# A change to a kernel

A Trainium2 kernel in Tile. Each change is traced through the code before it is run; then its result is given, and at the end why.

## The inputs

From the reference program:

~~~python
D_MODEL = 1024
BATCH = 1
SEQ = 512
DEPTH = 2
N_A = DEPTH // 2
N_B = DEPTH - N_A
CONV_WIDTH = 31
N_HEADS = 8
HEAD_DIM = 64
V_DIM = 2 * HEAD_DIM
QK_WIDTH = 2 * N_HEADS * HEAD_DIM
V_WIDTH = N_HEADS * V_DIM
N_BUCKETS = 32
MAX_DISTANCE = 128
Q_BLOCK = 128
N_EXPERTS = 16
N_GROUPS = 4
EXPERTS_PER_GROUP = N_EXPERTS // N_GROUPS
TOP_K = 2
D_EXPERT = 512
ALPHA = (2.0 * DEPTH) ** 0.25
BETA = (8.0 * DEPTH) ** -0.25
LN_EPS = 1e-5
kernel_name = "yoco_conformer_diffattn_grouped_moe"
_drawn_inputs = setup_inputs
def setup_inputs(seed: int = 0) -> dict:
    key = jax.random.key(seed)
    ks = jax.random.split(key, 32)
    nrm = jax.random.normal
    D, f32 = D_MODEL, jnp.float32
    w_kv_k = nrm(ks[9], (D, QK_WIDTH), f32) * D ** -0.5
    w_kv_v = nrm(ks[10], (D, V_WIDTH), f32) * D ** -0.5 * BETA
    return {
        "x": nrm(ks[0], (BATCH, SEQ, D), f32),
        "a_w_pw1": nrm(ks[1], (N_A, D, 2 * D), f32) * D ** -0.5,
        "a_b_pw1": 0.02 * nrm(ks[2], (N_A, 2 * D), f32),
        "a_w_dw": nrm(ks[3], (N_A, CONV_WIDTH, D), f32) * CONV_WIDTH ** -0.5,
        "a_b_dw": 0.02 * nrm(ks[4], (N_A, D), f32),
        "a_ln_g": 1.0 + 0.02 * nrm(ks[5], (N_A, D), f32),
        "a_ln_b": 0.02 * nrm(ks[6], (N_A, D), f32),
        "a_w_pw2": nrm(ks[7], (N_A, D, D), f32) * D ** -0.5 * BETA,
        "a_b_pw2": 0.02 * nrm(ks[8], (N_A, D), f32),
        "w_kv": jnp.concatenate([w_kv_k, w_kv_v], axis=1),
        "b_w_q": nrm(ks[11], (N_B, D, QK_WIDTH), f32) * D ** -0.5,
        "b_lambda": 0.1 * nrm(ks[12], (N_B, 4, HEAD_DIM), f32),
        "b_subln_g": 1.0 + 0.02 * nrm(ks[13], (N_B, V_DIM), f32),
        "b_w_o": nrm(ks[14], (N_B, V_WIDTH, D), f32) * V_WIDTH ** -0.5 * BETA,
        "rel_bias": 0.5 * nrm(ks[15], (N_BUCKETS, N_HEADS), f32),
        "ln_mix_g": 1.0 + 0.02 * nrm(ks[16], (DEPTH, D), f32),
        "ln_mix_b": 0.02 * nrm(ks[17], (DEPTH, D), f32),
        "ln_ffn_g": 1.0 + 0.02 * nrm(ks[18], (DEPTH, D), f32),
        "ln_ffn_b": 0.02 * nrm(ks[19], (DEPTH, D), f32),
        "router_w": nrm(ks[20], (D, N_EXPERTS), f32) * D ** -0.5,
        "router_bias": 0.01 * nrm(ks[21], (N_EXPERTS,), f32),
        "moe_w_gate": nrm(ks[22], (DEPTH, N_EXPERTS, D, D_EXPERT), f32) * D ** -0.5,
        "moe_w_up": nrm(ks[23], (DEPTH, N_EXPERTS, D, D_EXPERT), f32) * D ** -0.5,
        "moe_w_down": nrm(ks[24], (DEPTH, N_EXPERTS, D_EXPERT, D), f32) * D_EXPERT ** -0.5 * BETA,
    }
def setup_inputs(seed=0):
    import zlib
    import numpy as np
    out = dict(_drawn_inputs(seed))
    spreads = {}
    factors = {'a_b_pw1': 3.638, 'b_subln_g': 4.482}
    for name, (base, spread) in spreads.items():
        noise = np.random.default_rng([zlib.crc32(name.encode()), seed]).standard_normal(out[name].shape)
        drawn = base * np.exp(spread * noise) if base else spread * noise
        out[name] = __import__('jax').numpy.asarray(drawn.astype(out[name].dtype))
    for name, factor in factors.items():
        out[name] = (out[name] * factor).astype(out[name].dtype)
    return out
~~~

## The kernel

This version passes the check below. Parts that the changes do not touch are left out, as marked.

~~~python
import itertools
import math
from contextlib import ExitStack
import numpy as np
import concourse.bass as bass
import concourse.tile as tile
from concourse import mybir
from concourse._compat import with_exitstack
F32 = mybir.dt.float32
F32R = mybir.dt.float32r
F16 = mybir.dt.float16
I32 = mybir.dt.int32
# ... lines 13 to 15 left out
AX = mybir.AxisListType
PSUM = bass.MemoryType.PSUM
DRAM = bass.MemoryType.DRAM
P = 128
D = 1024
T = 512
NT = T // P
KC = D // P
TAPS = 31
HEADS = 8
E = 16
NG = 4
F = 512
EPS = 1e-5
ALPHA = 4.0 ** 0.25
# ... lines 31 to 37 stand in the diff
SEG_ORDER = (1, 4, 3, 0, 7, 5, 2, 6)
CV_BANKS = (4, 5, 6)
PE_BANKS = (0, 1, 2, 3)
STAT_BANKS = (2, 3, 7)
W1_LOW = 'VVGVGVVGVVVVVVVV'
HL_LOW = 'G'
W2_SLOT = (2, 3, 0, 1)
W2_LOW = 'VGGVGVGV'
LN_LOW = 'VVGGVVGG'
# ... lines 47 to 60 stand in the diff
    p = np.arange(P)
    c[:, C_ID:C_ID + P] = np.eye(P)
    c[:, C_TRI:C_TRI + P] = (p[:, None] < p[None, :])
    c[:, C_IOTA:C_IOTA + P] = p[None, :] + 1
    c[:, C_TID:C_TID + NT] = p[:, None] + P * np.arange(NT)[None, :]
    q = np.arange(4)
# ... lines 67 to 72 stand in the diff
    large = 16 + (np.log(nf / 16) / math.log(8.0) * 16).astype(np.int32)
    bucket = np.where(n < 16, n, np.minimum(large, 31))
    oh = np.zeros((33, L_REL), np.float32)
# ... lines 76 to 86 left out
    def add(self, eng, cost, fn, reads=(), writes=(), prio=0):
        i = len(self.todo)
        after = set()
# ... lines 90 to 126 left out
        self.tiles = tiles
# ... lines 128 to 139 left out
        self.buf, self.at = buf, 0
    def tile(self, shape):
        n = math.prod(shape[1:])
        v = self.buf[0:shape[0], self.at:self.at + n]
        self.at += n
        return v.rearrange("p (a b) -> p a b", b=shape[2]) if len(shape) == 3 else v
@with_exitstack
def trunk(ctx: ExitStack, tc, x, a_w_pw1, a_b_pw1, a_w_dw, a_b_dw, a_ln_g, a_ln_b, a_w_pw2, a_b_pw2,
# ... lines 148 to 151 left out
    V, A, G, S, PE = nc.vector, nc.scalar, nc.gpsimd, nc.sync, nc.tensor
    uid = [0]
    def nm(s):
        uid[0] += 1
        return f"{s}_{uid[0]}"
    cp = ctx.enter_context(tc.tile_pool(name="cp", bufs=1))
    ring = ctx.enter_context(tc.tile_pool(name="ring", bufs=1, reuse_waits="tile"))
# ... lines 159 to 167 left out
    dr = ctx.enter_context(tc.tile_pool(name="dr", bufs=1, space=DRAM))
    def pbank(tag, shape):
        p, n = psum[tag]
        return p.tile(shape, F32, tag=tag, name=nm(tag), bufs=n)
    def bank(shape):
        return pbank("mm", shape)
    def tbank(shape):
        return pbank("tp", shape)
    psum_plan(all=8)
    nxt, under_way = {}, []
# ... lines 178 to 183 left out
        return pool.tile(shape, F32, tag=tag, name=nm("raw"), bufs=n)
    def load(src, shape, raw=None):
        raw = place(shape) if raw is None else raw
        to = [(raw[:, i], part) for i, part in enumerate(src)] if isinstance(src, (list, tuple)) else [(raw, src)]
# ... lines 188 to 195 left out
    def parts(raw, first=V):
# ... lines 197 to 199 left out
        hi, lo = (ring.tile(list(src.shape), F32R, tag=t, name=nm(t), bufs=4) for t in ("hi", "lo"))
        split(hi, lo, src, low)
        return hi, lo
    def slots(pool):
# ... lines 204 to 209 left out
    def split(hi, lo, src, low=V):
# ... lines 211 to 213 left out
        PE.matmul(acc, sh, mh, start=first, stop=False)
        PE.matmul(acc, sh, ml, start=False, stop=False)
        return PE.matmul(acc, sl, mh, start=False, stop=last).ins
    xs = [dr.tile([T, D], F32, name=f"xs{i}") for i in range(2)]
# ... lines 218 to 220 left out
    ident = cp.tile([P, P], F32, name="ident")
    A.dma_start(ident, cst[:, C_ID:C_ID + P])
    cs = cp.tile([P, C_W - C_TID], F32, name="cs")
    G.dma_start(cs, cst[:, C_TID:C_W])
# ... lines 225 to 231 stand in the diff
    V.memset(ones, 1.0)
    zero = cp.tile([P, 1], F32, name="zero")
    V.memset(zero, 0.0)
    ones16 = cp.tile([P, P], F16, name="ones16")
# ... lines 236 to 238 left out
    with tc.tile_pool(name="wide0", bufs=1, reuse_waits="tile", side="right") as ip:
# ... lines 240 to 244 left out
    V.tensor_scalar(tidp, tid, 1.0, None, op0=ALU.add)
# ... lines 246 to 248 left out
    def piece_in(w, h):
        return w.rearrange("(h p j) f -> h p j f", h=2, j=4)[h]
    def transpose_tokens(dsts, src):
        for h in range(2):
            v, pt = channels(src, h), tbank([P, 4, P])
# ... lines 254 to 257 left out
    def negated_logits(l, dst, pl, mv, rs):
        _, gains, shifts = rterms[l]
        V.scalar_tensor_tensor(dst, gains, mv[:, 0:1], pl, op0=ALU.mult, op1=ALU.subtract)
        V.scalar_tensor_tensor(dst, dst, rs[:, 0:1], shifts, op0=ALU.mult, op1=ALU.subtract)
    def t4(name, shape, dt=F32):
        return cp.tile(shape, dt, tag=name, name=nm(name))
    def load_sigmoid(after):
# ... lines 265 to 273 stand in the diff
        def dve(cost, fn, reads=()):
            plan.add("DVE", cost, fn, reads, [rk])
        def ranks(rank, key, n):
            full = [P, n, 4, 4]
            before = R["before"][:, 0:n]
            plan.add("DVE", .06 + n / 60, lambda: V.tensor_tensor(
                before, key[:, :, None, :].to_broadcast(full), key[:, :, :, None].to_broadcast(full),
                op=ALU.subtract), [], [rk, "before"])
            plan.add("DVE", .06 + n / 60, lambda: V.tensor_tensor(
                before, before, tie4[:, None].to_broadcast(full), op=ALU.is_gt), [], [rk, "before"])
            plan.add("DVE", .06 + n / 60, lambda: V.tensor_reduce(rank, before, axis=AX.X, op=ALU.add),
                     ["before"], [rk])
# ... lines 286 to 296 left out
        done, pc = R["done"], R["pc"][:, :, 0:E]
# ... lines 298 to 304 left out
        dve(.08, lambda: V.scalar_tensor_tensor(pos[:, b], pc[:, b], 1.0, msk[:, b], op0=ALU.add, op1=ALU.mult),
            [("pc", b)])
        if last:
            def total():
# ... lines 309 to 315 stand in the diff
        V.tensor_scalar(pad, ips, 0.0, 4096.0, op0=ALU.is_equal, op1=ALU.mult)
        V.scalar_tensor_tensor(ix, ips, -1.0, pad, op0=ALU.add, op1=ALU.add)
    def select_tasks(plan, b, R, z, zk, banks, late):
        k = R.setdefault("picked", 0)
        R["picked"] += 1
        plan.add("DVE", .2, lambda: V.tensor_tensor(
            late["oh0"][:, b], iota1, R["pos"][:, b, 0:1].to_broadcast([P, P]), op=ALU.is_equal),
            [("route", b), "late"], [("oh", b), ("aT", 0)])
# ... lines 324 to 332 left out
        plan.add("DVE", .2, lambda: V.tensor_tensor(
            late["oh1"][:, b], iota1, R["pos"][:, b, 1:2].to_broadcast([P, P]), op=ALU.is_equal),
            [("route", b), "late"], [("oh1", b), ("aT", 1), "rel"])
        if k == NT - 1:
            ips = R["pc"][:, NT, E:E + 1]
# ... lines 338 to 340 left out
            plan.add("PE", .2, find, [("oh1", c) for c in range(NT)], [("pc", "ips")], 0)
            R["ix1"] = t4("ix1", [P, 1], I32)
            plan.add("DVE", .2, lambda: rows_of(R["ix1"], t4("pad1", [P, 1]), ips), [("pc", "ips")], ["ix1"])
            for h in range(2):
# ... lines 345 to 357 stand in the diff
        for k in (1, 2):
            V.tensor_tensor(g, g, gp[:, :, :, k - 1], op=ALU.subtract)
# ... lines 360 to 418 stand in the diff
            V.scalar_tensor_tensor(y[1][:, n], accs[n], R["last"][:, NT:NT + 1], y[0][:, n].bitcast(F32), op0=ALU.mult,
                                   op1=ALU.subtract)
            if not n:
                for b in range(NT):
                    V.tensor_scalar(to[:, b], iota1, R["last"][:, b:b + 1], None, op0=ALU.is_equal)
    def last_added(plan, b, src, dst, dk, banks, y, to, on_pe=False):
# ... lines 425 to 433 left out
                plan.add("DVE", .6, lambda c=c, bank_=bank_: V.tensor_tensor(dst[:, c], src[:, c], bank_, op=ALU.add),
                         [bkey], dk[n], 0)
    def norm_tasks(plan, b, r, hks, how, gains, gkeys, then=None, summed=None):
        add = plan.add
# ... lines 438 to 452 left out
            add("DVE", .07, lambda: V.scalar_tensor_tensor(nr, mv[:, 0:1], -1.0, rs, op0=ALU.mult, op1=ALU.mult),
                [mk, rk], [("nr", b)])
        for n, rv in enumerate(halves):
            c = slice(512 * n, 512 * (n + 1))
            if how[n] == "F":
                add("DVE", .66, lambda rv=rv, c=c, n=n: V.scalar_tensor_tensor(
                    rv, src[n], mv[:, 0:1], gains[0][:, c], op0=ALU.subtract, op1=ALU.mult),
                    [mk, *gkeys[:1], *sks[n]], hks[n])
                add("DVE", .66, lambda rv=rv, c=c: V.scalar_tensor_tensor(
                    rv, rv, rs, gains[1][:, c], op0=ALU.mult, op1=ALU.add), [rk, *gkeys[1:]], hks[n])
            else:
                add("ACT", .71, lambda rv=rv, n=n: A.activation(rv, src[n], AF.Identity, scale=rs[:, 0:1],
                                                                bias=nr[:, 0:1]), [rk, ("nr", b), *sks[n]], hks[n])
                for k, (e, op) in enumerate(zip(how[n], (ALU.mult, ALU.add))):
                    name, eng, cost = dict(V=("DVE", V, .6), G=("POOL", G, 1.2))[e]
                    add(name, cost, lambda rv=rv, c=c, k=k, eng=eng, op=op: eng.tensor_tensor(
                        rv, rv, gains[k][:, c], op=op), gkeys[k:k + 1], hks[n], NORM_PRIO)
            if then:
# ... lines 471 to 477 stand in the diff
            ways.append([*order[2:4], order[-1], *order[4:], *order[:2]])
            st.callback(ways.pop)
            xg_bufs = {}
            def onehot(pcol, n=1):
                oh = mp.tile([P, NT, P], F16, tag="oh", name=nm("oh"), bufs=3)
                full = [P, NT, n, P // n]
                nxt["hot"] = V.tensor_tensor(oh.rearrange("p b (n s) -> p b n s", n=n),
                                             iota1[:, None, None, 0:P // n].to_broadcast(full),
                                             pcol[:, :, :, None].to_broadcast(full), op=ALU.is_equal).ins
                return oh
            def slot_rows(ips, n, tag="ix", bufs=8):
                pad = mp.tile([P, 4], F32, tag="pad", name=nm("pad"))
# ... lines 490 to 501 stand in the diff
                t = mp.tile([P, 4], F32, tag="sgt", name=nm("sgt"))
                V.tensor_scalar(t[:, :n], gps[:, :, 2], 2.0 ** -24, None, op0=ALU.mult)
                V.scalar_tensor_tensor(t[:, :n], gps[:, :, 1], 2.0 ** -12, t[:, :n], op0=ALU.mult, op1=ALU.add)
                V.tensor_tensor(sg[:, :n], t[:, :n], gps[:, :, 0], op=ALU.add)
                return sg
            def gather(ixcol, i):
                if i % 2 not in xg_bufs:
                    xg_bufs[i % 2] = mp.tile([P, D], F32, name=f"xg{i}_{l}", bufs=1)
                    G.memset(xg_bufs[i % 2], 0.0)
                xg = xg_bufs[i % 2]
                G.indirect_dma_start(out=xg, out_offset=None, in_=xsrc[:, :],
                                     in_offset=bass.IndirectOffsetOnAxis(ap=ixcol, axis=0),
                                     bounds_check=T - 1, oob_is_err=False)
                return xg
            def half_view(t):
                return t[:, :].rearrange("t (h c) -> (t h) c", h=2)
            def gather_halves(ixcol, i):
                xg = xg_bufs[i % 2]
                G.indirect_dma_start(out=xg[:, 0:512], out_offset=None, in_=half_view(xsrc),
                                     in_offset=bass.IndirectOffsetOnAxis(ap=ixcol, axis=0),
                                     bounds_check=2 * T - 1, oob_is_err=False)
                return xg
            def new_xt():
                return [mp.tile([P, KC, P], F32R, tag=t, name=nm(t)) for t in ("xgh", "xgl")]
            def transposed(xg, to=None):
                xh, xl = to or new_xt()
                transpose_tokens(lambda h, pt: split(xh[:, 4 * h:4 * h + 4], xl[:, 4 * h:4 * h + 4], pt), xg)
                return xh, xl
# ... lines 530 to 536 left out
            def halves_out(w, third=V):
                raws = w if isinstance(w, list) else loads_out(w)
                return [parts(r.rearrange("p a b -> p (a b)").rearrange("p (j d) -> p j d", j=2), third if h else V)
                        for h, r in enumerate(raws)]
# ... lines 541 to 550 left out
            def gated(w, xT, between=None, sg=None):
                g = project(*xT, halves_in(w), between)
                if sg is None:
                    sg = mp.tile([P, F], F32, tag="sg", name=nm("sg"), bufs=1)
                A.activation(sg, g, AF.Silu)
                return sg
            def product(w, xT, sg):
                u = project(*xT, halves_in(w))
                V.tensor_tensor(sg, sg, u, op=ALU.mult)
                return sg
            def turned(hh):
                hT = mp.tile([P, 4, P], F32R, tag="hTh", name=nm("hTh"), bufs=1)
                hL = mp.tile([P, 4, P], F32R, tag="hTl", name=nm("hTl"), bufs=1)
                hv = hh.rearrange("t (p j) -> t j p", j=4)
                pt = tbank([P, 4, P])
                for j in range(4):
                    PE.transpose(pt[:, j], hv[:, j], ident)
                split(hT, hL, pt)
                return hT, hL
            def new_y():
                return mp.tile([P, D], F32, tag="y", name=nm("y"), bufs=Y_BUFS)
            def expert_out(wd, hT, hL, ixcol, gcol, y=None, third=V):
                wdp = halves_out(wd, third)
                y = new_y() if y is None else y
                accs = product_out(wdp, hT, hL)
                for n in range(2):
                    A.activation(y[:, n * 512:(n + 1) * 512], accs[n], AF.Copy, scale=gcol)
                G.indirect_dma_start(out=ydst[:, :], out_offset=bass.IndirectOffsetOnAxis(ap=ixcol, axis=0),
                                     in_=y, in_offset=None, bounds_check=T - 1, oob_is_err=False,
                                     compute_op=ALU.add)
            def product_out(wdp, hT, hL):
                accs = [bank([P, 512]) for _ in range(2)]
                for h in range(2):
                    for j in range(2):
                        wh, wl = wdp[h][j]
                        k = 2 * h + j
                        for n in range(2):
                            c = slice(n * 512, (n + 1) * 512)
                            mm3(accs[n], hT[:, k], hL[:, k], wh[:, 0, c], wl[:, 0, c], k == 0, k == 3)
                return accs
            rows, gate = {}, {}
            def find_rows(es, ohs):
                ips = tbank([P, len(es)])
                for k, e in enumerate(es):
                    if e not in ohs:
                        ohs[e] = onehot(R["pos"][:, :, e:e + 1])
                    for b in range(NT):
                        PE.matmul(ips[:, k:k + 1], ohs[e][:, b], tidp[:, b:b + 1], start=(b == 0), stop=(b == NT - 1))
                t = slot_rows(ips, len(es))
                for k, e in enumerate(es):
                    rows[e] = t[:, k:k + 1]
            def find(es, ohs):
                fps = tbank([P, len(es), 4])
                for k, e in enumerate(es):
# ... lines 605 to 613 stand in the diff
                        for b in range(NT):
                            V.tensor_scalar(R["last"][:, b:b + 1], fps[:, k, 3:4], -float(P * b), None, op0=ALU.add)
                    gate[e] = t[:, k:k + 1]
                    rows.setdefault(e, ix[:, k:k + 1])
            xT, ohs = {}, {}
            def extra_block(j):
                def t(name, shape, dt=F32):
                    return mp.tile(shape, dt, tag=name, name=nm(name), bufs=1)
                nb = R["nb"]
                pre3 = mp.tile([P, NT, P], F16, tag="oh", name=nm("pre3"), bufs=3)
# ... lines 624 to 627 left out
                pre = t("pre", [P, E])
# ... lines 629 to 631 left out
                s1 = t("ovs1", [P, E])
                V.tensor_scalar(s1, pre, float(j), None, op0=ALU.is_le)
                hot = t("ovhot", [P, E])
                V.scalar_tensor_tensor(hot, pin, float(j), s1, op0=ALU.is_gt, op1=ALU.mult)
                ev = t("ovev", [P, 1])
                V.tensor_tensor(s1, hot, R["pi"], op=ALU.mult)
                V.tensor_reduce(ev, s1, axis=AX.X, op=ALU.add)
# ... lines 639 to 645 stand in the diff
                off = t("ovoff", [P, 1])
                V.tensor_reduce(off, s1, axis=AX.X, op=ALU.add)
                hot_b = hot[:, None, :].to_broadcast([P, NT, E])
                w3 = t("ovw3", [P, NT, E])
                pj = t("ovpj", [P, NT, 1])
                V.tensor_tensor(w3, R["pos"], hot_b, op=ALU.mult)
# ... lines 652 to 656 left out
                    V.tensor_tensor(w3, R["gp"][:, :, :, k], hot_b, op=ALU.mult)
                    V.tensor_reduce(gj32[:, :, k:k + 1], w3, axis=AX.X, op=ALU.add)
                V.tensor_copy(gj, gj32)
                oh = onehot(pj, 2)
                ips = tbank([P, 1])
                gps = tbank([P, 1, 3])
                for b in range(NT):
# ... lines 664 to 708 stand in the diff
                    blk = extra_block(j)
                    for k, w in enumerate(weights_of(blk["er"])):
                        v = w.rearrange("(p j) d -> p j d", j=4)
                        for i, raw in enumerate(kept[k]):
                            A.dma_start(raw, v[:, 2 * i:2 * (i + 1)] if k == 2 else piece_in(w, i))
# ... lines 714 to 780 stand in the diff
                        run_block(dict(ix=rows["mid"], sg=gate["mid"], xg=ahd["mid"]), kept)
                        run_extra(0)
                    under_way.clear()
            return accs
    def split_tasks(plan, hi, lo, src, n, hk, lk, sk, low="V", prio=0, lprio=None, after=None):
# ... lines 786 to 794 left out
    def rows_out(plan, l, b, z, zk, acc, turned, logit, rx, norm, last=False):
        add = plan.add
        zs = [slice(512 * n, 512 * (n + 1)) for n in range(2)]
        for n in range(2):
            add("DVE", .6, lambda n=n: V.scalar_tensor_tensor(
                z[:, zs[n]], z[:, zs[n]], ALPHA, acc[n][0], op0=ALU.mult, op1=ALU.add), [acc[n][1]], [(zk, n)])
        for n in range(2):
            pt, pk = turned[n]
# ... lines 803 to 828 left out
                add("DVE", .07, lambda: V.scalar_tensor_tensor(
                    norm["nr"], norm["mv", b][:, 0:1], -1.0, norm["rs", b], op0=ALU.mult, op1=ALU.mult), [nk], ["nr"])
# ... lines 831 to 838 left out
                add("DVE", .66, lambda zv=zv, n=n, k=k, at=at, op=op: V.scalar_tensor_tensor(
                    zv(), zv(), at()[:, 0:1], norm[k][:, zs[n]], op0=op, op1=ALU.mult if k == "g" else ALU.add),
                    [nk, "ln_" + k], [(zk, n)], 1)
        for to, prio in ((xs[l], 0), (ys[l], 2)):
# ... lines 843 to 856 left out
                        pieces[i].append([ring.tile([P, 2, 512], F32R, tag=t, name=nm(t), bufs=4) for t in ("hi", "lo")])
# ... lines 858 to 873 left out
    ma = ma_stack.enter_context(tc.tile_pool(name="m0a", bufs=1, reuse_waits="tile"))
# ... lines 875 to 879 left out
    hh = [ma.tile([P, T + TAPS - 1], F32R, name=nm("hh")) for _ in range(2)]
    hl = [ma.tile([P, T + TAPS - 1], F32R, name=nm("hl")) for _ in range(2)]
    prod = [ma.tile([P, T], F32, name=nm("prod")) for _ in range(3)]
# ... lines 883 to 900 left out
    plan = Plan()
    add = plan.add
# ... lines 903 to 959 left out
        add("DVE", .1, lambda: V.tensor_copy(vt, bk[7][:, 0:41]), [("bk", 7)], ["vt"], 1)
# ... lines 961 to 967 left out
            add("DVE", .2, lambda u=u, pt=pt: V.tensor_copy(wT[:, 4 * u:4 * u + 4, 0:TAPS], pt[:, :, 0:TAPS]),
                [("bk", 7)], [("wT", u)], 1)
# ... lines 970 to 1028 left out
            add("DVE", .67, lambda c=c, na=na: V.scalar_tensor_tensor(
                h[:, c, TAPS - 1:], bk[na], vt[:, c:c + 1], sig, op0=ALU.add, op1=ALU.mult),
                [("bk", na), "sig"], [("h", c)])
# ... lines 1032 to 1038 left out
                add("DVE", .1, lambda: V.tensor_copy(gc, bk[7][:, 320:352]), [("bk", 7)] + slab_in, ["gc"], 2)
# ... lines 1040 to 1049 left out
                add("DVE", .1, lambda: V.tensor_copy(sums, pw), [("bk", 7)], ["sums"], 9)
# ... lines 1051 to 1073 left out
        at, w = None, 0
# ... lines 1075 to 1116 left out
                        add("DVE", .72, lambda v=v, dst=dst: V.tensor_scalar(
                            dst, h[:, c, v:v + T], wT[:, c, v:v + 1], bias, op0=ALU.mult, op1=ALU.add),
                            hk + wk + ["vt"], [dk], prio)
                    else:
                        src = y[c] if at[0] == "y" else bk[at[1]]
                        add("DVE", .663, lambda v=v, dst=dst, src=src: V.scalar_tensor_tensor(
                            dst, h[:, c, v:v + T], wT[:, c, v:v + 1], src, op0=ALU.mult, op1=ALU.add),
                            hk + wk + [at], [dk], prio)
# ... lines 1125 to 1177 left out
    def change():
        ma_stack.close()
        mb = mb_stack.enter_context(tc.tile_pool(name="m0b", bufs=1, reuse_waits="tile"))
        more0[0] = (sm0.enter_context(raw_pool("right")), "a", 2)
        late.update(g=mb.tile([P, D], F32, name="g0"), b=mb.tile([P, D], F32, name="b0"))
        late.update({("rx", i): mb.tile([P, KC, P], F32, name=nm("rxT")) for i in range(2)})
        late["oh0"] = mb.tile([P, NT, P], F32, name=nm("oh0"))
        late["rel"] = mb.tile([33, HEADS], F32, name="rel")
        late["rh"] = mb.tile([P, 2, L_REL], F32, name="rh")
        late["oh1"] = late["rh"][:, 0, 0:256].bitcast(F16).rearrange("p (a b) -> p a b", b=P)
# ... lines 1188 to 1288 left out
    cb = cst_.enter_context(tc.tile_pool(name="cmb0", bufs=1, reuse_waits="tile"))
# ... lines 1290 to 1364 left out
    def change():
# ... lines 1366 to 1369 left out
        at = ats.enter_context(tc.tile_pool(name="m1a", bufs=1, reuse_waits="tile"))
# ... lines 1371 to 1640 left out
~~~

## The check

Each version is built for the chip and then run in the instruction-level simulator with its race detector on. The run must end, and the outputs must be finite and agree with the reference within bounds. A version can fail by a data race, a semaphore race, a deadlock, NaN or inf, wrong values, a read of memory that it has not written, or a refusal by the build. The simulator fills memory that was never written with NaN and refuses most reads of bytes that still belong to an earlier tile. Tile gives a tile its slot at its first write; tiles of one tag take their slots in the order in which the code first writes them, while other ready work may be reordered; a deadlock over slots is found when the kernel is built. The race detector takes semaphore waits and drains, with what follows from them, as order. Queue order serves between TensorE's matmuls and transposes, except in the row-tile case below; on another engine it does not order a compute instruction's write after an earlier compute instruction's read, whatever the distance. It also counts as data races, when nothing orders them, two engines on one PSUM bank and 32-partition quadrant, reads included; two matmuls from different row tiles of one tiling mode into one bank and quadrant; and two Pool instructions in which different Q7 cores both read or both write the same 16 partitions, the cores being counted from each operand's start partition. A wait on an engine's compute instruction covers its earlier compute instructions. Most reads of SBUF or PSUM bytes last written under another tensor's name are refused, padding included.

## Change 1, to the kernel above

~~~diff
--- before.py
+++ after.py
@@ -31,7 +31,7 @@
 LAM0 = 0.8 - 0.6 * math.exp(-0.3 * 1)
 BIG = 1.0e30
 MAX_EXTRA = 12
-FIRST = ((0, 0), (1, 0), (0, 1), (2, 0), (1, 1), (0, 2), (2, 1), (1, 2), (0, 3))
+FIRST = ((0, 0), (1, 0), (0, 1), (2, 0), (1, 1), (0, 2), (2, 1), (1, 2), (2, 2))
 RAW = 4
 W_LOW = "VV" * 16
 SEGS = {0: 'G31', 1: 'V31', 2: 'G31', 3: 'V31', 4: 'P31', 5: 'V31', 6: 'P24 V7', 7: 'V31'}
@@ -47,14 +47,19 @@
 PRI = {'x': 3, 'w1': 0, 'diag': 2, 'prod': 0, 'add': 4, 'turn': 3, 'w2': 6, 'bp2': 8, 'gw': 3, 'conv': 5, 'tiny': 2, 'hh': 1}
 LN_PARTS = ((3, 6, 2), (0, 4), (7, 1, 5))
 FIRST_NORM = ("F", "F", "F", "GG", "VV", "GV", "F", "GG")
-MID = 12
+STATIC = 3
+SMALL = range(8, 14)
+MID = 14
+BY_RANK = (14, 3, 4, 5, 6, 7, 15, 8, 9, 10, 11, 12, 13)
+CAP = [64 if i in SMALL else P for i in range(E)]
 NORM_PRIO = 1
 Y_BUFS = 1
 IN_FLIGHT = 3
 LAST = ("GG", "GG", "F", "F", "GG", "VV", "F", "F")
 C_ID, C_TRI, C_IOTA, C_TID, C_TIE, C_EXP = 0, 128, 256, 384, 388, 404
 C_HALF = 420
-C_W = 421
+C_KROW, C_CAP, C_THR, C_KCOL, C_ECOL, C_ORD = 421, 437, 453, 460, 461, 462
+C_W = 494
 L_REL = 384
 def shape_constants():
     c = np.zeros((P, C_W), np.float32)
@@ -67,6 +72,17 @@
     c[:, C_TIE:C_TIE + 16] = np.where(q[None, :] < q[:, None], -2.0 ** -126, 0.0).reshape(1, -1)
     c[:, C_EXP:C_EXP + E] = np.arange(E)[None, :]
     c[:, C_HALF] = (p >= 64) - 2.0
+    e = np.arange(E)
+    c[:, C_KROW:C_KROW + E] = np.where(e < STATIC, -1e5, -e)
+    c[:, C_CAP:C_CAP + E] = CAP
+    c[:, C_THR:C_THR + 7] = 64 * np.arange(7)
+    c[:, C_KCOL] = np.where(p % E < STATIC, 1e6, -(p % E))
+    c[:, C_ECOL] = p % E
+    for q in range(2 * E):
+        for i in range(E):
+            v = (0 if i == q % E else 99) if q % E < STATIC else 99 if i < STATIC else BY_RANK.index(i)
+            c[q, C_ORD + E * (q // E) + i] = v
+            c[q, C_ORD + E * (1 - q // E) + i] = 99
     rel = 255 - np.arange(L_REL)
     n = np.maximum(rel, 0)
     nf = np.maximum(n, 1).astype(np.float32)
@@ -225,7 +241,8 @@
     tid = cs[:, 0:NT]
     tie4 = cs[:, C_TIE - C_TID:C_TIE - C_TID + 16].rearrange("p (a b) -> p a b", a=4)
     eidx = cs[:, C_EXP - C_TID:C_EXP - C_TID + E]
-    halfm2 = cs[:, C_HALF - C_TID:C_HALF - C_TID + 1]
+    halfm2, krow, caps, thr, kcol, ecol, ordt = (cs[:, a - C_TID:a - C_TID + n] for a, n in (
+        (C_HALF, 1), (C_KROW, E), (C_CAP, E), (C_THR, 7), (C_KCOL, 1), (C_ECOL, 1), (C_ORD, 2 * E)))
     mhalf = cp.tile([P, 8], F32, name="mhalf")
     V.memset(mhalf, -0.5)
     ones = cp.tile([P, P], F32, name="ones")
@@ -265,9 +282,11 @@
         A.activation(cp.tile([P, 1], F32, tag="sgl", name=nm("sgl")), after, AF.Sigmoid)
     def route_tasks(plan, b, R, room):
         if not R:
-            R.update({k: t4(k, [P, NT, E]) for k in ("aff", "sel", "o1", "pos")}, msk=t4("msk", [P, NT, E], F16),
+            pg = t4("pg", [P, NT, 2, E])
+            R.update({k: t4(k, [P, NT, E]) for k in ("aff", "sel", "o1")}, msk=t4("msk", [P, NT, E], F16),
+                     pg=pg, pos=pg[:, :, 0],
                      rank=t4("rank", [P, NT, NG, 4]), gs=t4("gs", [P, NT, NG]), gr=t4("grank", [P, NT, NG]),
-                     before=t4("before", [P, NG, 4, 4]), cnt=t4("cnt", [P, E]), pc=room)
+                     before=t4("before", [P, NG, 4, 4]), cnt=t4("cnt", [P, 2, E]), pc=room)
         aff, sel, o1, pos, msk, rank, gs, gr = (R[k] for k in ("aff", "sel", "o1", "pos", "msk", "rank", "gs", "gr"))
         g4 = lambda t: t[:, b].rearrange("p (g e) -> p g e", g=NG)
         rk = ("route", b)
@@ -309,7 +328,7 @@
                 for c in range(NT):
                     PE.matmul(pc[:, NT], ones16, msk[:, c], start=(c == 0), stop=(c == NT - 1))
             plan.add("PE", .2, total, [("route", c) for c in done], [("pc", NT)], 1)
-            plan.add("DVE", .07, lambda: V.tensor_copy(R["cnt"], pc[:, NT]), [("pc", NT)], ["cnt"], 2)
+            plan.add("DVE", .07, lambda: V.tensor_copy(R["cnt"], pc[:, NT, None, :].to_broadcast([P, 2, E])), [("pc", NT)], ["cnt"], 2)
             plan.add("ACT", 1.3, lambda: A.activation(cp.tile([P, 1], F32, tag="sgl", name=nm("sgl")), aff[:, b, 0:1],
                                                       AF.Silu), [rk], ["table"], 3)
     def rows_of(ix, pad, ips):
@@ -345,13 +364,43 @@
                 ks = slice(4 * h, 4 * h + 4)
                 split_tasks(plan, *(Later(lambda i=i, ks=ks: R["xT0"][:, i, ks]) for i in range(2)), banks[h][0], 512,
                             ("xT0", 0, h), ("xT0", 1, h), [banks[h][1], "xT0"])
-    def route_gates(R):
-        g, m1 = R["o1"], t4("gm1", [P, NT, 1])
+    def arrange(R, bank, room, pool):
+        def t(name, shape, dt=F32):
+            return pool.tile(shape, dt, tag=name, name=nm(name), bufs=1)
+        g, m1, pg, n = R["o1"], t4("gm1", [P, NT, 1]), R["pg"], 2 * E
         V.tensor_tensor(g, R["aff"], R["msk"], op=ALU.mult)
         V.tensor_reduce(m1, g, axis=AX.X, op=ALU.add)
         V.reciprocal(m1, m1)
         V.tensor_scalar(m1, m1, 1.0 / ALPHA, None, op0=ALU.mult)
-        V.tensor_tensor(g, g, m1.to_broadcast([P, NT, E]), op=ALU.mult)
+        V.tensor_tensor(pg[:, :, 1], g, m1.to_broadcast([P, NT, E]), op=ALU.mult)
+        pb, pt = bank([P, 512]), bank([P, NT, P])
+        PE.matmul(pb[0:n, 160:161], R["cnt"].rearrange("p a e -> p (a e)"), ident[:, 0:1], start=True, stop=True)
+        for b in range(NT):
+            PE.transpose(pt[0:n, b], pg[:, b].rearrange("p a e -> p (a e)"), ident)
+        pgT = room[0:n, 0:512].rearrange("p (b t) -> p b t", b=NT)
+        A.activation(pgT, pt[0:n], AF.Copy)
+        kr, hot = (R[k].rearrange("p a b c -> p (a b c)")[0:n, 0:m] for k, m in (("before", E), ("rank", n)))
+        kc, rank = t("kc", [n, 2]), t("krk", [n, 1])
+        V.scalar_tensor_tensor(kr, R["cnt"][0:n, 0], 16.0, krow[0:n], op0=ALU.mult, op1=ALU.add)
+        V.tensor_copy(kc[:, 1:2], pb[0:n, 160:161])
+        V.scalar_tensor_tensor(kc[:, 0:1], kc[:, 1:2], 16.0, kcol[0:n], op0=ALU.mult, op1=ALU.add)
+        V.tensor_scalar(kr, kr, kc[:, 0:1], None, op0=ALU.is_gt)
+        V.tensor_reduce(rank, kr, axis=AX.X, op=ALU.add)
+        V.tensor_scalar(hot, ordt[0:n], rank[:, 0:1], None, op0=ALU.is_equal)
+        PE.matmul(pb[:, 128:144], ecol[0:E].to_broadcast([E, P]), hot[0:E, 0:E], start=True, stop=True)
+        for b in range(NT):
+            PE.matmul(pb[:, n * b:n * (b + 1)], pgT[:, b], hot, start=True, stop=True)
+        PE.matmul(pb[:, 144:160], kc[0:E, 1:2].to_broadcast([E, P]), hot[0:E, 0:E], start=True, stop=True)
+        pii, pi = t4("pii", [P, E], I32), t4("pi", [P, E])
+        V.tensor_copy(pii, pb[:, 128:144])
+        slots, gates = R["sel"], R["aff"]
+        for k, to in enumerate((slots, gates)):
+            A.activation(to, pb[:, 0:n * NT].rearrange("p (b a e) -> p b a e", a=2, e=E)[:, :, k], AF.Copy)
+        V.tensor_copy(pi, pb[:, 128:144])
+        R.update(pos=slots, gates=gates, pi=pi, pii=pii, over=t("ovr", [P, E]))
+        V.tensor_tensor(R["over"], pb[:, 144:160], caps, op=ALU.subtract)
+    def gate_parts(R):
+        g = R["gates"]
         gp = t4("gp", [P, NT, E, 4], F16)
         V.tensor_copy(gp[:, :, :, 3], tidp[:, :, None].to_broadcast([P, NT, E]))
         V.tensor_copy(gp[:, :, :, 0], g)
@@ -360,59 +409,22 @@
             V.tensor_scalar(g, g, 4096.0, None, op0=ALU.mult)
             V.tensor_copy(gp[:, :, :, k], g)
         R["gp"] = gp
-        cnt = R["cnt"]
-        nb = t4("nb", [P, E])
-        nb2 = t4("nb2", [P, E])
-        V.tensor_scalar(nb, cnt, float(P), None, op0=ALU.is_gt)
-        for k in range(1, 6):
-            V.tensor_scalar(nb2, cnt, float(P + 64 * k), None, op0=ALU.is_gt)
-            V.tensor_tensor(nb, nb, nb2, op=ALU.add)
-        R["nb"] = nb
-    def bring_forward(R, pool):
+    def beyond_first(R, pool):
         def t(name, shape, dt=F32):
             return pool.tile(shape, dt, tag=name, name=nm(name), bufs=1)
-        nb, n = R["nb"], E - MID
-        over, sc, hot, h1, stay, pi = (t(k, [P, E]) for k in ("bfo", "bfs", "bfh", "bf1", "bfn", "bfp"))
-        mx, has, at = t("bfx", [P, 1]), t("bfa", [P, 1]), slice(MID, MID + 1)
-        V.tensor_scalar(sc, eidx, MID - .5, None, op0=ALU.is_gt)
-        V.scalar_tensor_tensor(over, nb, 0.0, sc, op0=ALU.is_gt, op1=ALU.mult)
-        V.tensor_scalar(sc, eidx, -1.0, float(E), op0=ALU.mult, op1=ALU.add)
-        V.tensor_tensor(sc, sc, over, op=ALU.mult)
-        V.tensor_reduce(mx, sc, axis=AX.X, op=ALU.max)
-        V.scalar_tensor_tensor(hot, sc, mx[:, 0:1], over, op0=ALU.is_equal, op1=ALU.mult)
-        V.tensor_scalar(has, mx, 0.0, None, op0=ALU.is_gt)
-        V.tensor_copy(h1, hot)
-        V.scalar_tensor_tensor(h1[:, at], hot[:, at], 1.0, has, op0=ALU.add, op1=ALU.subtract)
-        V.tensor_scalar(stay, hot, -1.0, 1.0, op0=ALU.mult, op1=ALU.add)
-        def change(a, k, tag):
-            rest = list(a.shape[3:])
-            full = [P, k, n] + rest
-            m = lambda v: (v[:, None, MID:E, None] if rest else v[:, None, MID:E]).to_broadcast(full)
-            old, new = t(tag + "o", [P, k, 1] + rest, a.dtype), t(tag + "n", [P, k, 1] + rest)
-            prod = pool.tile([P, NT, P], F16, tag="oh", name=nm("prod"), bufs=3).rearrange("p a b -> p (a b)")
-            prod = prod.bitcast(F32)[:, 0:math.prod(full[1:])]
-            prod = prod.rearrange("p (b e k) -> p b e k", b=k, e=n) if rest else prod.rearrange("p (b e) -> p b e", b=k)
-            G.tensor_copy(old, a[:, :, at])
-            G.tensor_tensor(prod, a[:, :, MID:E], m(h1), op=ALU.mult)
-            if rest:
-                V.tensor_reduce(new[:, :, 0], prod.rearrange("p b e k -> p b k e"), axis=AX.X, op=ALU.add)
-            else:
-                V.tensor_reduce(new, prod, axis=AX.X, op=ALU.add)
-            G.tensor_tensor(prod, old.to_broadcast(full), m(hot), op=ALU.mult)
-            G.tensor_tensor(a[:, :, MID:E], a[:, :, MID:E], m(stay), op=ALU.mult)
-            G.tensor_tensor(a[:, :, MID:E], a[:, :, MID:E], prod, op=ALU.add)
-            G.tensor_copy(a[:, :, at], new)
-        V.tensor_copy(pi, eidx)
-        for a, k, tag in ((pi[:, None], 1, "bfi"), (nb[:, None], 1, "bfb"), (R["pos"], NT, "bfq"), (R["gp"], NT, "bfg")):
-            change(a, k, tag)
-        V.tensor_tensor(nb[:, at], nb[:, at], has, op=ALU.subtract)
-        nx, nxi, pii = t("bfr", [P, 2]), t4("nxi", [P, 2], I32), t4("pii", [P, E], I32)
+        over, nb, has, nx, nxi = R["over"], t("nb", [P, E]), t("has", [P, 1]), t("nx", [P, 2]), t4("nxi", [P, 2], I32)
+        full = [P, E, 7]
+        many = pool.tile([P, NT, P], F16, tag="oh", name=nm("many"), bufs=3).rearrange("p a b -> p (a b)")
+        many = many.bitcast(F32)[:, 0:7 * E].rearrange("p (e k) -> p e k", k=7)
+        V.tensor_tensor(many, over[:, :, None].to_broadcast(full), thr[:, None, :].to_broadcast(full), op=ALU.is_gt)
+        V.tensor_reduce(nb, many, axis=AX.X, op=ALU.add)
+        V.tensor_scalar(has, nb[:, MID:MID + 1], 0.0, None, op0=ALU.is_gt)
+        V.tensor_tensor(nb[:, MID:MID + 1], nb[:, MID:MID + 1], has, op=ALU.subtract)
         V.tensor_reduce(nx[:, 0:1], nb, axis=AX.X, op=ALU.add)
         V.tensor_tensor(nx[:, 1:2], nx[:, 0:1], has, op=ALU.add)
         V.tensor_scalar(nx[:, 1:2], nx[:, 1:2], 0.0, None, op0=ALU.is_gt)
         V.tensor_copy(nxi, nx)
-        V.tensor_copy(pii, pi)
-        R.update(nxi=nxi, pi=pi, pii=pii, has=has)
+        R.update(nxi=nxi, has=has, nb=nb)
     def last_parts(R, accs, y, to):
         for n in range(2):
             A.activation(y[0][:, n], accs[n], AF.Copy, scale=R["last"][:, NT:NT + 1])
@@ -471,7 +483,7 @@
                 then(n)
     def raw_pool(side=None):
         return tc.tile_pool(name=nm("raw"), bufs=1, reuse_waits="tile", **({"side": side} if side else {}))
-    def moe(l, R, xsrc, ydst, more, order, pre):
+    def moe(l, R, xsrc, ydst, more, order, first):
         with ExitStack() as st:
             mp = st.enter_context(tc.tile_pool(name=f"moe{l}", bufs=2, reuse_waits="tile"))
             under_way.clear()
@@ -490,12 +502,12 @@
                 ix = mp.tile([P, 4], I32, tag=tag, name=nm(tag), bufs=bufs)
                 rows_of(ix[:, :n], pad[:, :n], ips)
                 return ix
-            def half_rows(ips, tag):
+            def half_rows(ips, n, tag="ix", bufs=8):
                 pad = mp.tile([P, 4], F32, tag="pad", name=nm("pad"))
-                ix = mp.tile([P, 1], I32, tag=tag, name=nm(tag), bufs=1)
-                V.tensor_scalar(pad[:, 0:1], ips, 0.0, 4096.0, op0=ALU.is_equal, op1=ALU.mult)
-                V.tensor_scalar(pad[:, 0:1], pad[:, 0:1], halfm2[:, 0:1], None, op0=ALU.add)
-                V.scalar_tensor_tensor(ix, ips, 2.0, pad[:, 0:1], op0=ALU.mult, op1=ALU.add)
+                ix = mp.tile([P, 4], I32, tag=tag, name=nm(tag), bufs=bufs)
+                V.tensor_scalar(pad[:, :n], ips, 0.0, 4096.0, op0=ALU.is_equal, op1=ALU.mult)
+                V.tensor_scalar(pad[:, :n], pad[:, :n], halfm2[:, 0:1], None, op0=ALU.add)
+                V.scalar_tensor_tensor(ix[:, :n], ips, 2.0, pad[:, :n], op0=ALU.mult, op1=ALU.add)
                 return ix
             def slot_gates(gps, n, tag="sgate", bufs=8):
                 sg = mp.tile([P, 4], F32, tag=tag, name=nm(tag), bufs=bufs)
@@ -605,9 +617,10 @@
                     for b in range(NT):
                         PE.matmul(fps[:, k], ohs[e][:, b], R["gp"][:, b, MID if e == "mid" else e], start=(b == 0),
                                   stop=(b == NT - 1))
-                t, ix = slot_gates(fps, len(es)), slot_rows(fps[:, :, 3], len(es))
+                t = slot_gates(fps, len(es))
+                ix = (half_rows if es[0] in SMALL else slot_rows)(fps[:, :, 3], len(es))
                 if "mid" in es:
-                    rows["mid"] = half_rows(fps[:, es.index("mid"), 3:4], "midix")
+                    rows["mid"] = half_rows(fps[:, es.index("mid"), 3:4], 1, "midix", 1)[:, 0:1]
                 for k, e in enumerate(es):
                     if e == E - 1:
                         V.tensor_copy(R["last"][:, NT:NT + 1], t[:, k:k + 1])
@@ -639,7 +652,8 @@
                 ei = t("ovei", [P, 1], I32)
                 V.tensor_copy(ei, ev)
                 er = nc.values_load(ei[0:1, 0:1], engines=(ET.Activation,), min_val=0, max_val=E - 1)
-                V.tensor_scalar(s1, pre, -64.0, float(P + 64 * j), op0=ALU.mult, op1=ALU.add)
+                V.tensor_scalar(s1, pre, -64.0, float(64 * j), op0=ALU.mult, op1=ALU.add)
+                V.tensor_tensor(s1, s1, caps, op=ALU.add)
                 V.scalar_tensor_tensor(s1[:, MID:MID + 1], R["has"], 64.0, s1[:, MID:MID + 1], op0=ALU.mult,
                                        op1=ALU.add)
                 V.tensor_tensor(s1, s1, hot, op=ALU.mult)
@@ -664,45 +678,58 @@
                     PE.matmul(ips, oh[:, b], tidp[:, b:b + 1], start=(b == 0), stop=(b == NT - 1))
                 for b in range(NT):
                     PE.matmul(gps[:, 0], oh[:, b], gj[:, b], start=(b == 0), stop=(b == NT - 1))
-                ix = half_rows(ips, "ovix")
+                ix = half_rows(ips, 1, "ovix", 1)
                 sg = slot_gates(gps, 1, "ovsg", 1)
                 xg = gather_halves(ix[:, 0:1], MID + 3)
                 return dict(er=er, ix=ix[:, 0:1], sg=sg[:, 0:1], xg=xg)
             def weights_of(er):
                 return [w[l, bass.ds(er, 1)].rearrange("o a b -> (o a) b") for w in (moe_w_gate, moe_w_up, moe_w_down)]
-            def run_block(blk, w):
-                pt, v = tbank([P, 4, P]), blk["xg"][:, 0:512].rearrange("t (p j) -> t j p", j=4)
-                for j in range(4):
-                    PE.transpose(pt[:, j], v[:, j], ident)
-                xs = blk["xg"][:, 512:1024].rearrange("p (a b) -> p a b", a=4)
-                A.activation(xs, pt, AF.Copy)
+            def both_in(xs, w, between=None):
                 acc = bank([P, F])
                 for k in range(KC):
                     h, j = k // 4, k % 4
+                    if k == 4 and between:
+                        between()
                     for at_, wm in ((64, w[0]), (0, w[1])):
                         PE.matmul(acc[at_:at_ + 64], xs[:, j, 64 * h:64 * (h + 1)], wm[h][:, j], start=(k == 0),
                                   stop=(k == KC - 1))
-                y = new_y()
-                hh = y[0:64, 0:F]
+                return acc
+            def turned_halves(xg, xs):
+                pt, v = tbank([P, 4, P]), xg[:, 0:512].rearrange("t (p j) -> t j p", j=4)
+                for j in range(4):
+                    PE.transpose(pt[:, j], v[:, j], ident)
+                A.activation(xs, pt, AF.Copy)
+                return xs
+            def small_product(w, xs, between=None, hh=None):
+                acc = both_in(xs, w, between)
+                if hh is None:
+                    hh = mp.tile([P, F], F32, tag="sg", name=nm("sg"), bufs=1)[0:64]
                 A.activation(hh, acc[64:128], AF.Silu)
                 V.tensor_tensor(hh, hh, acc[0:64], op=ALU.mult)
+                return hh
+            def small_turned(hh, hs):
                 pt, v = tbank([P, 4, 64]), hh.rearrange("t (p j) -> t j p", j=4)
                 for j in range(4):
                     PE.transpose(pt[:, j], v[:, j], ident[0:64, 0:64])
-                hs = mp.tile([P, NT, P], F16, tag="oh", name=nm("hs"), bufs=3).rearrange("p a b -> p (a b)")
-                hs = hs.bitcast(F32).rearrange("p (a b) -> p a b", a=4)
                 A.activation(hs, pt, AF.Copy)
+                return hs
+            def small_out(w, hs, yo, ixcol, gcol):
                 acc = bank([P, 512])
-                wd = [r.rearrange("p a b -> p (a b)").rearrange("p (j d) -> p j d", j=2) for r in w[2]]
+                wd = [r.rearrange("p a b -> p (a b)").rearrange("p (j d) -> p j d", j=2) for r in w]
                 for k in range(4):
                     for n in range(2):
                         PE.matmul(acc[64 * n:64 * (n + 1)], hs[:, k], wd[k // 2][:, k % 2, 512 * n:512 * (n + 1)],
                                   start=(k == 0), stop=(k == 3))
-                yo = y[:, 512:1024]
-                A.activation(yo, acc, AF.Copy, scale=blk["sg"])
-                G.indirect_dma_start(out=half_view(ydst), out_offset=bass.IndirectOffsetOnAxis(ap=blk["ix"], axis=0),
+                A.activation(yo, acc, AF.Copy, scale=gcol)
+                G.indirect_dma_start(out=half_view(ydst), out_offset=bass.IndirectOffsetOnAxis(ap=ixcol, axis=0),
                                      in_=yo, in_offset=None, bounds_check=2 * T - 1, oob_is_err=False,
                                      compute_op=ALU.add)
+            def run_block(blk, w):
+                xs = turned_halves(blk["xg"], blk["xg"][:, 512:1024].rearrange("p (a b) -> p a b", a=4))
+                y = new_y()
+                hs = mp.tile([P, NT, P], F16, tag="oh", name=nm("hs"), bufs=3).rearrange("p a b -> p (a b)")
+                hs = small_turned(small_product(w[:2], xs, hh=y[0:64, 0:F]), hs.bitcast(F32).rearrange("p (a b) -> p a b", a=4))
+                small_out(w[2], hs, y[:, 512:1024], blk["ix"], blk["sg"])
             def run_extra(j):
                 n_ovf = nc.values_load(R["nxi"][0:1, 0:1], min_val=0, max_val=MAX_EXTRA)
                 with tc.If(n_ovf > j):
@@ -714,67 +741,104 @@
                     run_block(blk, kept)
                     if j + 1 < MAX_EXTRA:
                         run_extra(j + 1)
-            at, kept = {}, []
-            def weight(k, e):
-                w = (moe_w_gate, moe_w_up, moe_w_down)[k]
-                if pre:
-                    return [pre.pop(0), pre.pop(0) if pre else
-                            load(piece_in(w[l, e], 1), [P, 4, F])]
-                if e < MID:
-                    return w[l, e]
+            at, kept, ahead, pre = {}, [], {}, {}
+            for i, piece in enumerate(first):
+                pre.setdefault(FIRST[i // 2], []).append(piece)
+            def weight_ap(k, e):
+                if e < STATIC:
+                    return (moe_w_gate, moe_w_up, moe_w_down)[k][l, e]
                 if e not in at:
                     at[e] = nc.values_load(R["pii"][0:1, e:e + 1], engines=(ET.SP,), min_val=0, max_val=E - 1)
-                v = weights_of(at[e])[k]
-                if e > MID:
-                    return v
-                kept.append((loads_out if k == 2 else loads_in)(v))
-                return kept[-1]
+                return weights_of(at[e])[k]
+            def weight(k, e):
+                if (k, e) in ahead:
+                    return ahead.pop((k, e))
+                got = pre.pop((k, e), [])
+                w = weight_ap(k, e) if len(got) < 2 else None
+                if k == 2:
+                    v = w.rearrange("(p j) d -> p j d", j=4) if len(got) < 2 else None
+                    got = got + [load(v[:, 2 * h:2 * h + 2], [P, 2, D]) for h in range(len(got), 2)]
+                else:
+                    got = got + [load(piece_in(w, h), [P, 4, F]) for h in range(len(got), 2)]
+                if e == MID:
+                    kept.append(got)
+                return got
+            def weights_both(e):
+                ws = [weight_ap(k, e) for k in range(2)]
+                got = [[load(piece_in(w, h), [P, 4, F]) for w in ws] for h in range(2)]
+                return [[g[k] for g in got] for k in range(2)]
             groups = {1: [1, 4, 5], 2: [6, 7], 3: [8, 9], 5: [10, 11], 7: [12, 13], 9: [14, 15, "mid"]}
-            sg = {}
+            sg, hh, hT = {}, {}, {}
             R["last"] = t4("last", [P, NT + 1])
             xT[0], rows[1] = (R["xT0"][:, 0], R["xT0"][:, 1]), R["ix1"]
             ahd = {1: gather(rows[1], 1)}
-            for e in (0, 2, 3):
+            for e in (0, 2):
                 ohs[e] = onehot(R["pos"][:, :, e:e + 1])
-            sg[0] = gated(weight(0, 0), xT[0])
-            find_rows([0, 2, 3], ohs)
+            def turn_x(e):
+                if e in SMALL:
+                    xs = mp.tile([P, KC, P], F32R, tag="xgl", name=nm("xgl")).bitcast(F32)
+                    xT[e] = turned_halves(ahd[e], xs[:, 0:4])
+                else:
+                    xT[e] = transposed(ahd[e])
+            def turn_h(e):
+                if e in SMALL:
+                    hs = mp.tile([P, 4, P], F32R, tag="hTh", name=nm("hTh"), bufs=1).bitcast(F32)
+                    hT[e] = small_turned(hh[e], hs.rearrange("p a b -> p (a b)")[:, 0:256].rearrange("p (a b) -> p a b", a=4))
+                else:
+                    hT[e] = turned(hh[e])
+            def first_part(e, between=None):
+                if e in SMALL:
+                    hh[e] = small_product(weights_both(e), xT[e], between)
+                else:
+                    sg[e] = gated(weight(0, e), xT[e], between)
+            first_part(0)
+            find_rows([0, 2], ohs)
             for e in range(E):
                 if e + 1 < E:
-                    xT[e + 1] = transposed(ahd[e + 1])
+                    turn_x(e + 1)
                 for i in range(e + 2, min(e + 4, E)):
-                    if e == MID and i == e + 3:
-                        ahd["mid"] = gather_halves(rows["mid"], i)
-                    elif i in rows and i not in ahd:
-                        ahd[i] = gather(rows[i], i)
+                    if i in rows and i not in ahd:
+                        ahd[i] = (gather_halves if i in SMALL else gather)(rows[i], i)
+                if e == MID:
+                    ahd["mid"] = gather_halves(rows["mid"], 0)
                 turned_x = nxt["low"]
-                with tc.issue_after(nxt["hot"]) if e == 0 else ExitStack():
-                    hh, hT = product(weight(1, e), xT[e], sg[e]), []
+                if e not in SMALL:
+                    with tc.issue_after(nxt["hot"]) if e == 0 else ExitStack():
+                        hh[e] = product(weight(1, e), xT[e], sg[e])
+                if e == 0:
+                    with tc.issue_after(turned_x):
+                        arrange(R, bank, new_y(), mp)
+                        gate_parts(R)
+                        ohs[3] = onehot(R["pos"][:, :, 3:4])
                 for i in groups.get(e, ()):
                     if i == "mid":
                         beyond = mp.tile([P, NT, 1], F32, tag="mid", name=nm("mid"), bufs=1)
                         V.tensor_scalar(beyond, R["pos"][:, :, MID:MID + 1], -float(P), None, op0=ALU.add)
                         ohs[i] = onehot(beyond, 2)
                     else:
-                        ohs[i] = onehot(R["pos"][:, :, i:i + 1])
+                        ohs[i] = onehot(R["pos"][:, :, i:i + 1], 2 if i in SMALL else 1)
                 if e + 1 < E:
-                    sg[e + 1] = gated(weight(0, e + 1), xT[e + 1], lambda: hT.append(turned(hh)))
+                    first_part(e + 1, lambda: turn_h(e))
                 else:
-                    hT.append(turned(hh))
+                    turn_h(e)
                     nxt["turned"] = nxt["high"]
                 if e == 0:
                     with tc.issue_after(turned_x):
-                        route_gates(R)
                         find([0, 2, 3], ohs)
                 if e in groups:
                     find(groups[e], ohs)
                 if e == 2:
                     with tc.issue_after(turned_x):
-                        bring_forward(R, mp)
-                if e < E - 1:
-                    expert_out(weight(2, e), *hT[0], rows[e], gate[e])
+                        beyond_first(R, mp)
+                if e in SMALL:
+                    small_out(weight(2, e), hT[e], new_y()[:, 512:1024], rows[e], gate[e])
+                elif e < E - 1:
+                    expert_out(weight(2, e), *hT[e], rows[e], gate[e])
                 else:
-                    accs = product_out(halves_out(weight(2, e), G), *hT[0])
+                    accs = product_out(halves_out(weight(2, e), G), *hT[e])
                 if e == MID:
+                    for k in (1, 2):
+                        ahead[k, E - 1] = weight(k, E - 1)
                     under_way.clear()
                     some = nc.values_load(R["nxi"][0:1, 1:2], min_val=0, max_val=1)
                     with tc.If(some > 0):
~~~

### Trace

1. Hunks in order.
   - `FIRST` ends in (2,2) instead of (0,3).
   - `STATIC`, `SMALL` = 8..13, `MID` = 14, `BY_RANK` and `CAP` appear; the constants grow to `C_W = 494`.
   - `cs` is sliced into seven views.
   - `pos` becomes half 0 of the new `pg` [P,4,2,16]; `cnt` becomes [P,2,16], filled by a broadcast copy.
   - `arrange` replaces the first half of `route_gates`: two "mm" banks, a "y" tile, PE permutations, writes into `sel`, `aff`, `pii`, `pi`, `ovr`.
   - `gate_parts` is the rest without the counting of `nb`; `beyond_first` replaces `bring_forward`.
   - `half_rows` takes n columns; `find` picks it for small groups.
   - The extra offset uses `caps`.
   - `run_block` is cut into helpers, which also serve experts 8 to 13.
   - `weight`, `weights_both`, `ahead` and the expert loop are rewritten.

2. Constants. `C_KROW` covers 421..436, `C_CAP` 437..452, `C_THR` 453..459, then 460, 461, and `C_ORD` 462..493. That ends at 494 = `C_W`, with no overlap. `cs` holds 494-384 = 110 columns and one DMA fills it. `q` is reused as a loop variable only after its printed use in the tie line. Lines 76 to 86 are left out.

3. Is the rank a permutation? `kr` is 16·cnt+krow on 32 rows and `kc` is 16·cnt-(p%16).
   - For a dynamic expert, static columns carry -1e5, and 16·512 = 8192 cannot lift them. Ties break by index and self is not greater, so ranks are 0..12, all different.
   - `BY_RANK` lists 14,3..7,15,8..13, which is each of 3..15 once, so `ordt == rank` marks one column.
   - A static row has `kc` above 1e6, so its rank is 0, matching the 0 at i = q%16. The unused half is 99.
   - `hot` is therefore a 32x32 block diagonal permutation: positions in rows 0..15, gates in rows 16..31. All the numbers are exact in fp32.

4. `arrange` on the PE.
   - The first matmul has K=128, M=32, and writes `pb[0:32,160:161]`. `ident[:,0:1]` selects row 0 of `cnt`, so partition q gets cnt[q%16]. Every row of `cnt` is the same, because `ones16` summed it.
   - The four transposes write `pt[0:32,b]`, 128 columns each, 2 KiB in all. `pgT` is copied whole before its readers.
   - Later groups write `pb` columns 128..143, 0..127 and 144..159. Each is one matmul with start and stop. Could a start destroy column 160 or the earlier groups? The Trainium skill's PSUM page says `first_mm` clears the bits of the bank, not the data, and no group here accumulates over two matmuls. Closed.
   - Row tiles: K is 128, 32 or 16, always from partition 0, so no pair starts in different rows. Engine against PE on `pb` is one tile, which Tile serializes.

5. Reused tiles. `kr` takes the first 16 of the 64 elements of `before`, and `hot` the first 32 of the 64 in `rank`. Both are written before the read, on partitions 0..31. `sel` and `aff` are overwritten by ACT with [P,4,16] views of `pb`. `aff` was read by the product into `g` earlier in the code, so that WAR is a tracked edge. `pg[:, :, 1]` is written by V before the transposes, and half 0 by the routing of every block. No unwritten byte is read.

6. Who used the old `pos`? `select_tasks` uses columns 0 and 1, and `ohs[0]`, `ohs[2]` are made before `arrange`. All are static columns, which the permutation leaves in place. `ohs[3]` is made after it, and `find([0,2,3])` after `gate_parts`. Consistent.

7. Tag "oh", three slots: 0, 2, 3; then 1, 4, 5 at e=1 after the find at e=0; at e=2, 6 and 7, then `many`. Each earlier user is read before the next set in code order. `many` needs 7·16 = 112 floats of 256. Tag "y", one slot: the room of `arrange` is last read by the permuting matmuls, before expert 0's y. No cycle.

8. Tags "sg" and "hTh", one slot each. Going from 7 to 8, `both_in` runs `turn_h(7)` at k=4, which reads `hh[7]`; only afterwards is the new "sg" tile written by Silu. `hTh` of 8 is written during first_part(9), after `expert_out(7)` in the code. From 13 to 14, `gated` has `between` ahead of its tile too. At e=15 the else branch turns last. Closed.

9. Gather buffers. e=0: row 2 goes to buffer 0; e=1: 3 to buffer 1, after `turn_x(2)`; e=2: 4 and 5, after `turn_x(3)`. e=5: 8 into buffer 0, after `turn_x(6)`. e=12: 15 into buffer 1, after `turn_x(13)`. At e=14 "mid" goes to buffer 0, whose expert 14 was turned at e=13, and the extra blocks use index 17, buffer 1, whose 15 was turned at e=14 before the If. Both buffers were zeroed on first use, so skipped rows stay finite.

10. Small path arithmetic. `onehot(..., 2)` repeats 64 slots on both partition halves; `half_rows` gives 2·(t+1)-2 and 2·(t+1)-1, hence both halves of a row. After transposing, columns 64h..64h+63 hold half h, and `wm[h][:, j]` matches `piece_in`. Up lands on acc 0..63 and gate on 64..127, which are column tiles. The output puts half n on partitions 64n.., matching `ix`. The small y writes and sends columns 512..1023 only. Scatter adds into `half_view(ydst)` are on the same tensor as the full-row ones, so they are ordered as accesses of `ydst`.

11. Overflow. over = sorted count - cap, at most 448, and the thresholds 0..384 give up to 7 blocks. Block j starts at cap+64(j-pre), plus 64 at MID when `has`, the first 64 there being the "mid" block from position 128. That agrees with `beyond` = pos-128. `nb[MID]` is reduced by `has`. Right.

12. Weights. `pii` is loaded on SP from e=3 on, with values 3..15 inside the bounds. `kept` is appended by weight(0,14), weight(1,14), weight(2,14), in the order `run_extra` expects, with shapes [P,4,F] and [P,2,D]. Down pieces of `first` are as in FIRST's (2,0), (2,1) and (2,2).

13. Could `ahead` deadlock? Before the If, 6 kept pieces are live, with 2 of gate 15 and 4 ahead: 12 slots. `place` and the pool sizes are left out. FIRST names 18 pieces, most of them for loading before the MoE, which points to more than 12 slots but does not prove it. Nothing printed shows a cycle.

14. Legality. lhsT with a step-0 free dim is a plain access pattern within one partition. PSUM writes are fp32. Pool ops on PSUM: none. Each VectorE op has at most one PSUM input, `over` included. `pc[:, NT, None, :]` broadcasts 16 columns twice into `cnt`. DVE operands all start at partition 0 in the new code except `acc[64:128]`, which only ACT reads.

15. Weighing. No fault was followed to an end. The riskiest new access is the permutation through `pb`, closed by the single-matmul groups and the exact rank table of step 3. The remaining doubt is the hidden raw slots of step 13 and the builder's view of the broadcast stationary operands. Forecast: the version passes.

Verdict before the run: it passes the check (chance of passing: 77 in 100).

### Result

The version passed the check. It also gave the right result on a Trainium2 chip.

## Why change 1 passed

A near version deadlocked:

~~~text
DeadlockException: Deadlock detected!
Tile hi_967_5977 (needed by I-5979, InstActivation from kernel.py::227) is waiting for a slot of tag 'hi' of pool 'ring' (bufs=4); all of that tag's slots are held by hi_955_5926, hi_957_5930, hi_959_5934, hi_961_5938.
Tile sg_640_4236 (needed by I-4210, BassTileConditionalBlock from kernel.py::843) is waiting for a slot of tag 'sg' of pool 'moe0' (bufs=1); all of that tag's slots are held by sg_618_4134.
If the tiles on a line above must be live at the same time, raise bufs= for their tag or give some of them another tag.
  line 1700, in kernel: with tile.TileContext(nc) as tc:
~~~

From that version to this one:

~~~diff
--- before.py
+++ after.py
@@ -701,7 +701,8 @@
                 A.activation(xs, pt, AF.Copy)
                 return xs
-            def small_product(w, xs, between=None):
+            def small_product(w, xs, between=None, hh=None):
                 acc = both_in(xs, w, between)
-                hh = mp.tile([P, F], F32, tag="sg", name=nm("sg"), bufs=1)[0:64]
+                if hh is None:
+                    hh = mp.tile([P, F], F32, tag="sg", name=nm("sg"), bufs=1)[0:64]
                 A.activation(hh, acc[64:128], AF.Silu)
                 V.tensor_tensor(hh, hh, acc[0:64], op=ALU.mult)
@@ -728,5 +729,5 @@
                 y = new_y()
                 hs = mp.tile([P, NT, P], F16, tag="oh", name=nm("hs"), bufs=3).rearrange("p a b -> p (a b)")
-                hs = small_turned(small_product(w[:2], xs), hs.bitcast(F32).rearrange("p (a b) -> p a b", a=4))
+                hs = small_turned(small_product(w[:2], xs, hh=y[0:64, 0:F]), hs.bitcast(F32).rearrange("p (a b) -> p a b", a=4))
                 small_out(w[2], hs, y[:, 512:1024], blk["ix"], blk["sg"])
             def run_extra(j):
~~~

The easiest place to break was the `sg` tag, one slot in pool `moe0`. At e = `MID`, `first_part(e + 1, ...)` fills `sg[15]`. Then comes `with tc.If(some > 0):`, and only the next trip reads it, in `product(weight(1, e), xT[e], sg[e])`. Inside that If, `run_block` calls `small_product`, which the change also uses for experts 8 to 13 and which takes an `sg` tile by default.

The line that keeps it right is `small_product(w[:2], xs, hh=y[0:64, 0:F])`: in the block `hh` lies in the left half of the `y` tile, and `small_out` uses `y[:, 512:1024]`. The old `run_block` also used `hh = y[0:64, 0:F]`. Expert 14's `y` has its scatter written ahead of the If, so that single slot can come free.

Without `hh=`, the message shows `sg_640_4236`, needed by a `BassTileConditionalBlock`, waiting for the slot held by `sg_618_4134`: likely `sg[15]`. Its reader follows the If in the code, while the If needs the slot first. The `hi` line is likely only work stuck behind that cycle; the message names its instruction as an `InstActivation` at `kernel.py::227`, a source line that is left out, and it does not show what keeps the reader behind the `If`. The deciding rules, that a tag has as many slots as its `bufs`, that tiles of one tag take their slots in the order in which the code first writes them, and that a Tile `If` is scheduled as one unit, come from the code, the message, the text of the check and the Tile page.

The trace in hindsight. The pass was forecast without its main reason. Step 8 checked tag `sg` from 7 to 8, from 13 to 14 and at 15, and wrote "Closed" without the If at e = 14, the place where the near version stopped. Step 10's "The small y writes and sends columns 512..1023 only" holds for experts 8 to 13; in `run_block` columns 0..511 of partitions 0..63 also receive `hh`. Step 13 looked at the right place, but for raw weight slots, and rested on the left-out `place` and pool sizes; the build settles that doubt, and it settles step 15's doubt over broadcast stationary operands. The rank, block and gather counts of steps 3, 9 and 11 recount correctly.

To carry over. When a helper that allocates from a one-slot tag is also called inside a Tile `If`, check whether a tile of that tag is written before the `If` and read after it.
